# A change to a kernel

A Trainium2 kernel in Tile. Each change is traced through the code before it is run; then its result is given, and at the end why.

## The inputs

From the reference program:

~~~python
D_MODEL = 1024
BATCH = 1
SEQ = 256
DEPTH = 4
N_MIXERS = 3
HEAD_DIM = 64
ROT_DIM = HEAD_DIM // 4
ROPE_THETA = 500000.0
NORM_EPS = 1e-6
D_FF = 4 * D_MODEL
DIFF_HEADS = D_MODEL // (2 * HEAD_DIM)
DIFF_QK_WIDTH = DIFF_HEADS * 2 * HEAD_DIM
DIFF_V_DIM = 2 * HEAD_DIM
DIFF_IN = 2 * DIFF_QK_WIDTH + DIFF_HEADS * DIFF_V_DIM
DENSE_Q_BLOCK = 128
MOBA_HEADS = D_MODEL // HEAD_DIM
MOBA_BLOCK = 256
MOBA_TOPK = 3
MOBA_Q_CHUNK = 32
MOBA_IN = 3 * MOBA_HEADS * HEAD_DIM
SWA_HEADS = D_MODEL // HEAD_DIM
SWA_KV_HEADS = SWA_HEADS // 8
SWA_WINDOW = 128
SWA_Q_BLOCK = SWA_WINDOW
SWA_IN = (SWA_HEADS + 2 * SWA_KV_HEADS) * HEAD_DIM
N_DIFF = (DEPTH + 2) // 3
N_MOBA = (DEPTH + 1) // 3
N_SWA = DEPTH // 3
kernel_name = "hybrid_diff_moba_swa_sink_trunk"
_drawn_inputs = setup_inputs
def setup_inputs(seed: int = 0) -> dict:
    key = jax.random.key(seed)
    ks = jax.random.split(key, 24)
    f32 = jnp.float32
    nrm = lambda k, shape, scale: jax.random.normal(k, shape, f32) * scale
    x = jax.random.normal(ks[0], (BATCH, SEQ, D_MODEL), f32)
    positions = jnp.broadcast_to(jnp.arange(SEQ, dtype=jnp.int32)[None, :], (BATCH, SEQ))
    return {
        "x": x,
        "positions": positions,
        "attn_norm_g": 1.0 + nrm(ks[1], (DEPTH, D_MODEL), 0.02),
        "mlp_norm_g": 1.0 + nrm(ks[2], (DEPTH, D_MODEL), 0.02),
        "diff_w_in": nrm(ks[3], (N_DIFF, D_MODEL, DIFF_IN), D_MODEL ** -0.5),
        "diff_w_out": nrm(ks[4], (N_DIFF, DIFF_HEADS * DIFF_V_DIM, D_MODEL), (DIFF_HEADS * DIFF_V_DIM) ** -0.5),
        "diff_lam_q1": nrm(ks[5], (N_DIFF, HEAD_DIM), 0.1),
        "diff_lam_k1": nrm(ks[6], (N_DIFF, HEAD_DIM), 0.1),
        "diff_lam_q2": nrm(ks[7], (N_DIFF, HEAD_DIM), 0.1),
        "diff_lam_k2": nrm(ks[8], (N_DIFF, HEAD_DIM), 0.1),
        "diff_subln_g": 1.0 + nrm(ks[9], (N_DIFF, DIFF_V_DIM), 0.02),
        "moba_w_in": nrm(ks[10], (N_MOBA, D_MODEL, MOBA_IN), D_MODEL ** -0.5),
        "moba_w_out": nrm(ks[11], (N_MOBA, MOBA_HEADS * HEAD_DIM, D_MODEL), (MOBA_HEADS * HEAD_DIM) ** -0.5),
        "swa_w_in": nrm(ks[12], (N_SWA, D_MODEL, SWA_IN), D_MODEL ** -0.5),
        "swa_b_in": nrm(ks[13], (N_SWA, SWA_IN), 0.02),
        "swa_sinks": nrm(ks[14], (N_SWA, SWA_HEADS), 0.5),
        "swa_w_out": nrm(ks[15], (N_SWA, SWA_HEADS * HEAD_DIM, D_MODEL), (SWA_HEADS * HEAD_DIM) ** -0.5),
        "mlp_w_up": nrm(ks[16], (DEPTH, D_MODEL, D_FF), D_MODEL ** -0.5),
        "mlp_w_down": nrm(ks[17], (DEPTH, D_FF, D_MODEL), 0.5 * D_FF ** -0.5),
        "final_norm_g": 1.0 + nrm(ks[18], (D_MODEL,), 0.02),
    }
def setup_inputs(seed=0):
    import zlib
    import numpy as np
    out = dict(_drawn_inputs(seed))
    spreads = {}
    factors = {'mlp_norm_g': 3.19,
     'diff_subln_g': 3.591,
     'swa_b_in': 24.706,
     'swa_sinks': 20.581,
     'final_norm_g': 8.299}
    for name, (base, spread) in spreads.items():
        noise = np.random.default_rng([zlib.crc32(name.encode()), seed]).standard_normal(out[name].shape)
        drawn = base * np.exp(spread * noise) if base else spread * noise
        out[name] = __import__('jax').numpy.asarray(drawn.astype(out[name].dtype))
    for name, factor in factors.items():
        out[name] = (out[name] * factor).astype(out[name].dtype)
    return out
~~~

## The kernel

This version passes the check below.

~~~python
import math
from contextlib import ExitStack
import numpy as np
import concourse.bass as bass
import concourse.tile as tile
from concourse import mybir
from concourse._compat import with_exitstack
from concourse.masks import make_identity
F32 = mybir.dt.float32
F32R = mybir.dt.float32r
I32 = mybir.dt.int32
AF = mybir.ActivationFunctionType
OP = mybir.AluOpType
AX = mybir.AxisListType
P = 128
D = 1024
S = 256
NT = S // P
DEPTH = 4
FF = 4096
HD = 64
EPS = 1e-6
THETA = 500000.0
NEG = -1.0e38
LOOK = 3
def f(ap):
    return ap.bitcast(F32)
@with_exitstack
def trunk(ctx: ExitStack, tc: tile.TileContext, xT, positions, ang, mng, diff_w_in, diff_w_out,
          lq1, lk1, lq2, lk2, subg, moba_w_in, moba_w_out, swa_w_in, swa_b_in, swa_sinks,
          swa_w_out, w_up, w_down, fng, outT):
    nc = tc.nc
    V, A, G, T = nc.vector, nc.scalar, nc.gpsimd, nc.tensor
    cst = ctx.enter_context(tc.tile_pool(name="cst", bufs=1))
    sb = ctx.enter_context(tc.tile_pool(name="sb", bufs=2))
    ps = ctx.enter_context(tc.tile_pool(name="ps", bufs=4, space=bass.MemoryType.PSUM))
    def bank(tag, name):
        return ps.tile([P, 512], F32, tag=tag, name=name, bufs=4)
    todo, staged = [], []
    def piece(*loads):
        todo.append(loads)
    def stage():
        i = len(staged)
        raw = sb.tile([P, 2048], F32, tag="raw", name=f"raw{i}", bufs=3)
        for dst, src in todo[i]:
            nc.sync.dma_start(dst(raw), src)
        hi = sb.tile([P, 2048], F32R, tag="whi", name=f"whi{i}", bufs=4)
        lo = sb.tile([P, 2048], F32R, tag="wlo", name=f"wlo{i}", bufs=4)
        for h in range(2):
            s = slice(h * 1024, (h + 1) * 1024)
            A.activation(hi[:, s], raw[:, s], AF.Copy)
            V.tensor_tensor(lo[:, s], raw[:, s], f(hi[:, s]), op=OP.subtract)
        staged.append((hi, lo))
    used = [0]
    def take():
        i = used[0]
        used[0] += 1
        while len(staged) < min(len(todo), i + LOOK + 1):
            stage()
        return staged[i]
    def r3(n):
        return lambda t: t.rearrange("p (a b) -> p a b", a=n)
    def in_piece(w, kh, cols):
        wv = w.rearrange("(a p) c -> p a c", p=P)
        loads, at = [], 0
        for c0, n in cols:
            loads.append((
                lambda t, at=at, n=n: r3(4)(t)[:, :, at:at + n],
                wv[:, 4 * kh:4 * kh + 4, c0:c0 + n],
            ))
            at += n
        assert at == 512
        piece(*loads)
    def row_piece(w, g):
        piece((r3(2), w[256 * g:256 * g + 256, :].rearrange("(a p) c -> p a c", p=P)))
    def list_pieces():
        for i in range(DEPTH):
            mixer, slot = i % 3, i // 3
            if mixer == 2:
                wi = swa_w_in[slot]
                piece((r3(8), wi[:, 1024:1280].rearrange("(a p) c -> p a c", p=P)))
                for c in range(2):
                    for kh in range(2):
                        in_piece(wi, kh, [(256 * c, 256), (512 + 256 * c, 256)])
                wo = swa_w_out[slot].rearrange("(h b p) c -> h p b c", h=2, p=HD)
                for g in range(4):
                    piece(*[
                        (lambda t, h=h: r3(2)(t)[HD * h:HD * h + HD], wo[h, :, 2 * g:2 * g + 2, :])
                        for h in range(2)
                    ])
            else:
                wi = (diff_w_in if mixer == 0 else moba_w_in)[slot]
                for c in (0, "v", 1, 2, "v", 3):
                    for kh in range(2):
                        if c == "v":
                            v0 = 2048 + 512 * sum(1 for x in order_v if x == (i, 0))
                            in_piece(wi, kh, [(v0, 512)])
                        else:
                            in_piece(wi, kh, [(256 * c, 256), (1024 + 256 * c, 256)])
                    if c == "v":
                        order_v.append((i, 0))
                wo = (diff_w_out if mixer == 0 else moba_w_out)[slot]
                for g in range(4):
                    row_piece(wo, g)
            for g in range(16):
                piece((r3(8), w_up[i, :, 256 * g:256 * g + 256].rearrange("(a p) c -> p a c", p=P)))
                if g > 0:
                    row_piece(w_down[i], g - 1)
            row_piece(w_down[i], 15)
    order_v = []
    list_pieces()
    hT = [cst.tile([P, 512], F32, name=f"hT{j}") for j in range(4)]
    xv = xT.rearrange("(b p) t -> p b t", p=P)
    for j in range(4):
        nc.scalar.dma_start(r3(2)(hT[j]), xv[:, 2 * j:2 * j + 2, :])
    gn = cst.tile([P, 3 * DEPTH * 8], F32, name="gn")
    gv = gn[:, :].rearrange("p (k l b) -> p k l b", k=3, l=DEPTH)
    nc.scalar.dma_start(gv[:, 0], ang)
    nc.scalar.dma_start(gv[:, 1], mng)
    nc.scalar.dma_start(gv[:, 2, 0], fng)
    ident = cst.tile([P, P], F32, name="ident")
    make_identity(nc, ident)
    ones = cst.tile([P, 1], F32, name="ones")
    G.memset(ones, 1.0)
    causal = cst.tile([P, 3, P], F32, name="causal")
    band = cst.tile([P, 3, P], F32, name="band")
    for m in (causal, band):
        G.memset(m, 0.0)
        for j in (0, 2):
            G.affine_select(out=m[:, j, :], in_=m[:, j, :], compare_op=OP.is_ge, fill=NEG, base=0,
                            pattern=[[-1, P]], channel_multiplier=1)
    G.affine_select(out=band[:, 1, :], in_=band[:, 1, :], compare_op=OP.is_gt, fill=NEG, base=0,
                    pattern=[[1, P]], channel_multiplier=-1)
    def bcast(dram, n):
        return bass.AP(tensor=dram.tensor, offset=dram.offset, ap=[[0, P], [1, n]])
    posi = cst.tile([P, NT], I32, name="posi")
    nc.scalar.dma_start(posi, positions)
    posf = cst.tile([P, NT], F32, name="posf")
    V.tensor_copy(posf, posi)
    inv = np.float32(THETA) ** (-np.arange(0, 16, 2, dtype=np.float32) / np.float32(16))
    invt = cst.tile([P, NT, 8], F32, name="invt")
    for j in range(8):
        G.memset(invt[:, :, j:j + 1], float(inv[j]))
    an = cst.tile([P, NT, 8], F32, name="an")
    V.tensor_tensor(an, invt, posf[:, :, None].to_broadcast([P, NT, 8]), op=OP.mult)
    MAGIC = 12582912.0
    def nearest(src, period):
        q = cst.tile([P, NT, 8], F32, name="q")
        V.tensor_scalar(q, src, 1.0 / period, None, op0=OP.mult)
        V.tensor_scalar(q, q, MAGIC, None, op0=OP.add)
        V.tensor_scalar(q, q, -MAGIC, None, op0=OP.add)
        return q
    def cut(x, bits):
        m, e = math.frexp(x)
        return math.ldexp(math.floor(m * 2 ** bits), e - bits)
    big = 128.0 * math.pi
    n1 = nearest(an, big)
    rest = big
    for _ in range(3):
        c = cut(rest, 8)
        rest -= c
        V.scalar_tensor_tensor(an, n1, -c, an, op0=OP.mult, op1=OP.add)
    an_lo = cst.tile([P, NT, 8], F32, name="an_lo")
    V.tensor_scalar(an_lo, n1, -rest, None, op0=OP.mult)
    n2 = nearest(an, 2.0 * math.pi)
    rest = 2.0 * math.pi
    c = cut(rest, 16)
    rest -= c
    V.scalar_tensor_tensor(an, n2, -c, an, op0=OP.mult, op1=OP.add)
    V.scalar_tensor_tensor(an_lo, n2, -rest, an_lo, op0=OP.mult, op1=OP.add)
    V.tensor_tensor(an, an, an_lo, op=OP.add)
    PI = 3.1415925
    V.tensor_scalar(an, an, PI, -PI, op0=OP.min, op1=OP.max)
    cc = cst.tile([P, NT, 16], F32, name="cc")
    sn = cst.tile([P, NT, 8], F32, name="sn")
    nsn = cst.tile([P, NT, 8], F32, name="nsn")
    ab = cst.tile([P, NT, 8], F32, name="ab")
    V.scalar_tensor_tensor(ab, an, -1.0, an, op0=OP.mult, op1=OP.max)
    V.tensor_scalar(ab, ab, -1.0, math.pi / 2, op0=OP.mult, op1=OP.add)
    A.activation(sn, an, AF.Sin)
    A.activation(cc[:, :, 0:8], ab, AF.Sin)
    V.tensor_copy(cc[:, :, 8:16], cc[:, :, 0:8])
    V.tensor_scalar(nsn, sn, -1.0, None, op0=OP.mult)
    lam_init = [0.8 - 0.6 * math.exp(-0.3 * i) for i in (0, 3)]
    lv = cst.tile([P, 4, 2, HD], F32, name="lv")
    for j, t in enumerate((lq1, lk1, lq2, lk2)):
        nc.scalar.dma_start(lv[:, j], bass.AP(tensor=t.tensor, offset=t.offset, ap=[[0, P], [HD, 2], [1, HD]]))
    lp = cst.tile([P, 2, 2, HD], F32, name="lp")
    V.tensor_tensor(lp, lv[:, 0::2], lv[:, 1::2], op=OP.mult)
    ls = cst.tile([P, 2, 2], F32, name="ls")
    V.tensor_reduce(ls, lp, axis=AX.X, op=OP.add)
    A.activation(ls, ls, AF.Exp)
    nlam = cst.tile([P, 2], F32, name="nlam")
    V.tensor_tensor(nlam, ls[:, 1], ls[:, 0], op=OP.subtract)
    for s in range(2):
        V.tensor_scalar(nlam[:, s:s + 1], nlam[:, s:s + 1], -lam_init[s], None, op0=OP.add)
    sg = cst.tile([P, 2], F32, name="sg")
    nc.scalar.dma_start(sg, subg)
    for s in range(2):
        V.tensor_scalar(sg[:, s:s + 1], sg[:, s:s + 1], 1.0 - lam_init[s], None, op0=OP.mult)
    sink = cst.tile([P, 16], F32, name="sink")
    nc.scalar.dma_start(sink, bcast(swa_sinks, 16))
    nsink = cst.tile([P, 16], F32, name="nsink")
    V.tensor_scalar(nsink, sink, -1.0, None, op0=OP.mult)
    bias = cst.tile([P, 1280], F32, name="bias")
    nc.scalar.dma_start(bias, bcast(swa_b_in, 1280))
    def rsqrt(y, x, n):
        t = sb.tile([P, n], F32, tag=f"nw{n}", name="nw")
        V.tensor_scalar(y.bitcast(I32), x.bitcast(I32), -0.5, 1597463007.0, op0=OP.mult, op1=OP.add)
        for _ in range(3):
            V.tensor_tensor(t, y, y, op=OP.mult)
            V.scalar_tensor_tensor(t, t, -0.5, x, op0=OP.mult, op1=OP.mult)
            V.scalar_tensor_tensor(y, t, 1.5, y, op0=OP.add, op1=OP.mult)
    class Normed:
        pass
    def new_norm(gain):
        n = Normed()
        n.gain, n.hi, n.lo, n.acc = gain, [], [], None
        return n
    def norm_part(n, j):
        hi = sb.tile([P, 512], F32R, tag=f"hghi{j}", name=f"hghi{j}", bufs=1)
        lo = sb.tile([P, 512], F32R, tag=f"hglo{j}", name=f"hglo{j}", bufs=1)
        for b in range(2):
            s = slice(256 * b, 256 * b + 256)
            g = n.gain[:, 2 * j + b:2 * j + b + 1]
            A.activation(hi[:, s], hT[j][:, s], AF.Copy, scale=g)
            V.scalar_tensor_tensor(lo[:, s], hT[j][:, s], g, f(hi[:, s]), op0=OP.mult, op1=OP.subtract)
        n.hi.append(hi)
        n.lo.append(lo)
        norm_sum(n, j)
    def norm_sum(n, j):
        sq = sb.tile([P, 512], F32, tag="relu", name="sq")
        A.activation(sq, hT[j], AF.Square)
        if j == 0:
            n.acc = sq
        else:
            acc = sb.tile([P, 512], F32, tag="u", name="acc2")
            V.tensor_tensor(acc, n.acc, sq, op=OP.add)
            n.acc = acc
    def norm_factor(n):
        p = bank("wk", "p_sum")
        for t in range(NT):
            for b in range(2):
                T.matmul(p[:, t:t + 1], n.acc[:, 256 * b + P * t:256 * b + P * t + P], ones,
                         start=(b == 0), stop=(b == 1))
        x = sb.tile([P, NT], F32, tag="nx", name="nx")
        V.tensor_scalar(x, p[:, 0:NT], 1.0 / D, EPS, op0=OP.mult, op1=OP.add)
        r = sb.tile([P, NT], F32, tag="nr", name="nr")
        rsqrt(r, x, NT)
        return r
    def along(col):
        p = bank("wk", "p_row")
        for t in range(NT):
            T.matmul(p[:, P * t:P * t + P], col[:, t:t + 1].to_broadcast([P, P]), ident,
                     start=True, stop=True)
        row = sb.tile([P, S], F32, tag="row", name="row")
        V.tensor_copy(row, p[:, :S])
        return row
    def mm3(out, lh, ll, rh, rl, start, stop, **kw):
        T.matmul(out, lh, rh, start=start, stop=False, **kw)
        T.matmul(out, lh, rl, start=False, stop=False, **kw)
        T.matmul(out, ll, rh, start=False, stop=stop, **kw)
    def proj(n, widths):
        width, pieces = widths
        parts = [take() for _ in range(pieces)]
        kb = 8 // pieces
        out = []
        for t in range(NT):
            p = bank("acc", "p_in")
            for k in range(8):
                hi, lo = (r3(kb)(x)[:, k % kb, :] for x in parts[k // kb])
                s = slice(256 * (k % 2) + P * t, 256 * (k % 2) + P * t + P)
                ah, al = n.hi[k // 2][:, s], n.lo[k // 2][:, s]
                T.matmul(p[:, :width], ah, hi, start=(k == 0), stop=False)
                T.matmul(p[:, :width], ah, lo, start=False, stop=False)
                T.matmul(p[:, :width], al, hi, start=False, stop=(k == 7))
            out.append(p)
        return out
    def rope(x, nsub):
        ta = sb.tile([P, NT, nsub, 16], F32, tag="ropea", name="ropea")
        tb = sb.tile([P, NT, nsub, 16], F32, tag="ropeb", name="ropeb")
        V.tensor_tensor(ta, x[:, :, :, 0:16], cc[:, :, None, :].to_broadcast([P, NT, nsub, 16]), op=OP.mult)
        V.tensor_tensor(tb[:, :, :, 0:8], x[:, :, :, 8:16],
                        nsn[:, :, None, :].to_broadcast([P, NT, nsub, 8]), op=OP.mult)
        V.tensor_tensor(tb[:, :, :, 8:16], x[:, :, :, 0:8],
                        sn[:, :, None, :].to_broadcast([P, NT, nsub, 8]), op=OP.mult)
        V.tensor_tensor(x[:, :, :, 0:16], ta, tb, op=OP.add)
    def scores(q, k, mask, sinks):
        p = bank("wk", "p_s")
        T.matmul(p[:, 0:P], q(0), k(1), start=True, stop=True)
        T.matmul(p[:, P:3 * P], q(1), k(2), start=True, stop=True)
        ns = sb.tile([P, 3 * P], F32, tag="ns", name="ns", bufs=2)
        nm = sb.tile([P, NT], F32, tag="nm", name="nm", bufs=4)
        l = sb.tile([P, NT], F32, tag="l", name="l", bufs=4)
        e = sb.tile([P, 3 * P], F32, tag="e", name="e", bufs=4)
        mk = mask[:, :, :].rearrange("p a b -> p (a b)")
        for t in range(NT):
            s = slice(0, P) if t == 0 else slice(P, 3 * P)
            V.tensor_tensor_reduce(ns[:, s], p[:, s], mk[:, s], op0=OP.add, op1=OP.min, scale=-1.0,
                                   scalar=3.0e38 if sinks is None else sinks[1], accum_out=nm[:, t:t + 1])
            A.activation(e[:, s], ns[:, s], AF.Exp, bias=nm[:, t:t + 1], scale=-1.0, accum_out=l[:, t:t + 1])
        if sinks is not None:
            es = sb.tile([P, NT], F32, tag="es", name="es", bufs=2)
            A.activation(es, nm, AF.Exp, bias=sinks[0])
            V.tensor_tensor(l, l, es, op=OP.add)
        return e, l
    def transposed(e):
        p = bank("wk", "p_t")
        for j in range(3):
            T.transpose(p[:, P * j:P * j + P], e[:, P * j:P * j + P], ident)
        t = sb.tile([P, 3 * P], F32, tag="et", name="et", bufs=3)
        A.activation(t, p[:, :3 * P], AF.Copy)
        return t
    def times_v(o, et, v):
        T.matmul(o(0), et[:, 0:P], v(0), start=True, stop=True)
        T.matmul(o(1), et[:, P:2 * P], v(0), start=True, stop=False)
        T.matmul(o(1), et[:, 2 * P:3 * P], v(1), start=False, stop=True)
    pair = []
    def out_part(o, gain, b):
        p = bank("wk", "p_o")
        for t in range(NT):
            T.transpose(p[:, P * t:P * t + P], o[:, t, :], ident)
        if b % 2 == 0:
            pair[:] = [sb.tile([P, 512], F32R, tag=f"u{x}", name=f"o{x}", bufs=4) for x in "hl"]
        hi, lo = (x[:, S * (b % 2):S * (b % 2) + S] for x in pair)
        if gain is None:
            A.activation(hi, p[:, :S], AF.Copy)
            V.tensor_tensor(lo, p[:, :S], f(hi), op=OP.subtract)
        else:
            A.activation(hi, p[:, :S], AF.Copy, scale=gain)
            V.scalar_tensor_tensor(lo, p[:, :S], gain, f(hi), op0=OP.mult, op1=OP.subtract)
        return hi, lo
    def diff_block(slot, q, k, v, b):
        e, l = [], []
        for c in range(2):
            x, y = scores(lambda t, c=c: q(c, t), lambda n, c=c: k(c, n), causal, None)
            e.append(x)
            l.append(y)
        c2 = sb.tile([P, NT], F32, tag="c2", name="c2")
        V.reciprocal(c2, l[1])
        V.scalar_tensor_tensor(c2, c2, nlam[:, slot:slot + 1], l[0], op0=OP.mult, op1=OP.mult)
        for t in range(NT):
            s = slice(0, P) if t == 0 else slice(P, 3 * P)
            V.scalar_tensor_tensor(e[0][:, s], e[1][:, s], c2[:, t:t + 1], e[0][:, s], op0=OP.mult, op1=OP.add)
        et = transposed(e[0])
        p = bank("wk", "p_av")
        times_v(lambda t: p[:, P * t:P * t + P], et, v)
        ss = sb.tile([P, NT], F32, tag="ss", name="ss")
        junk = sb.tile([P, P], F32, tag="junk", name="junk")
        for t in range(NT):
            A.activation(junk, p[:, P * t:P * t + P], AF.Square, accum_out=ss[:, t:t + 1])
        rl = sb.tile([P, NT], F32, tag="rl", name="rl")
        V.reciprocal(rl, l[0])
        V.scalar_tensor_tensor(ss, ss, 1.0 / P, rl, op0=OP.mult, op1=OP.mult)
        V.tensor_tensor(ss, ss, rl, op=OP.mult)
        V.tensor_scalar(ss, ss, EPS, None, op0=OP.add)
        y = sb.tile([P, NT], F32, tag="ry", name="ry")
        rsqrt(y, ss, NT)
        V.tensor_tensor(y, y, rl, op=OP.mult)
        o = sb.tile([P, NT, P], F32, tag="o", name="o")
        for t in range(NT):
            A.activation(o[:, t, :], p[:, P * t:P * t + P], AF.Copy, scale=y[:, t:t + 1])
        return out_part(o, sg[:, slot:slot + 1], b)
    def head_block(q, k, v, mask, sinks, b):
        p = bank("wk", "p_av")
        pv = p[:, :2 * P].rearrange("p (t h e) -> p t h e", t=NT, h=2)
        rl = sb.tile([P, NT, 2], F32, tag="rl2", name="rl2")
        ets = []
        for c in range(2):
            e, l = scores(lambda t, c=c: q(c, t), lambda n, c=c: k(c, n), mask, None if sinks is None else sinks[c])
            V.reciprocal(rl[:, :, c], l)
            ets.append(transposed(e))
        for c in range(2):
            times_v(lambda t, c=c: pv[:, t, c, :], ets[c], lambda n, c=c: v(c, n))
        o = sb.tile([P, NT, P], F32, tag="o", name="o")
        V.tensor_tensor(o[:, :, :].rearrange("p t (h e) -> p t h e", h=2), pv,
                        rl[:, :, :, None].to_broadcast([P, NT, 2, HD]), op=OP.mult)
        return out_part(o, None, b)
    def turn(dst, src, t, blocks, scale):
        p = bank("wk", "p_qk")
        n = len(blocks)
        for j, blk in enumerate(blocks):
            T.transpose(p[:, P * j:P * j + P], blk, ident)
        for d, lo, hi, sc in dst:
            A.activation(d[:, :, P * t:P * t + P], p[:, P * lo:P * hi].rearrange("p (b m) -> p b m", m=P),
                         AF.Copy, scale=sc)
    def mixer_layer(i, n):
        mixer, slot = i % 3, i // 3
        r = norm_factor(n)
        parts = []
        if mixer == 2:
            p = proj(n, (256, 1))
            kv = sb.tile([P, NT, 256], F32, tag="kv", name="kv", bufs=1)
            for t in range(NT):
                V.scalar_tensor_tensor(kv[:, t, :], p[t][:, :256], r[:, t:t + 1], bias[:, 1024:1280],
                                       op0=OP.mult, op1=OP.add)
            rope(kv[:, :, 0:P].rearrange("p t (s e) -> p t s e", e=HD), 2)
            kT = sb.tile([P, 1, S], F32, tag="kTs", name="kTs", bufs=1)
            for t in range(NT):
                turn([(kT, 0, 1, 1.0)], None, t, [kv[:, t, 0:P]], None)
            for c in range(2):
                p = proj(n, (512, 2))
                qn = sb.tile([P, NT, 512], F32, tag="qn", name="qn")
                for t in range(NT):
                    for h in range(2):
                        s = slice(256 * h, 256 * h + 256)
                        o = qn[:, t, :].rearrange("p (b h e) -> p b h e", h=2, e=HD)[:, :, h, :]
                        bs = bias[:, 512 * h + 256 * c:512 * h + 256 * c + 256]
                        V.scalar_tensor_tensor(o, p[t][:, s].rearrange("p (b e) -> p b e", e=HD), r[:, t:t + 1],
                                               bs.rearrange("p (b e) -> p b e", e=HD), op0=OP.mult, op1=OP.add)
                rope(qn[:, :, :].rearrange("p t (s e) -> p t s e", e=HD), 8)
                qT = sb.tile([P, 4, S], F32, tag="qT", name="qTs")
                for t in range(NT):
                    turn([(qT, 0, 4, 0.125)], None, t, [qn[:, t, P * b:P * b + P] for b in range(4)], None)
                for b in range(4):
                    h = 4 * c + b
                    parts.append(head_block(
                        lambda s, t, b=b, qT=qT: qT[HD * s:HD * s + HD, b, P * t:P * t + P],
                        lambda s, m: kT[HD * s:HD * s + HD, 0, 0:P * m],
                        lambda s, m: kv[:, m, P + HD * s:P + HD * s + HD],
                        band,
                        [(sink[:, h + 8 * s:h + 8 * s + 1], nsink[:, h + 8 * s:h + 8 * s + 1]) for s in range(2)],
                        h,
                    ))
        else:
            v = sb.tile([P, NT, 1024], F32, tag="v", name="v", bufs=1)
            vdone = 0
            waiting = []
            for c in (0, "v", 1, 2, "v", 3):
                p = proj(n, (512, 2))
                if c == "v":
                    for t in range(NT):
                        A.activation(v[:, t, 512 * vdone:512 * vdone + 512], p[t], AF.Copy, scale=r[:, t:t + 1])
                    vdone += 1
                else:
                    qk = sb.tile([P, NT, 512], F32, tag="qn", name="qk")
                    for t in range(NT):
                        A.activation(qk[:, t, :], p[t], AF.Copy, scale=r[:, t:t + 1])
                    rope(qk[:, :, :].rearrange("p t (s e) -> p t s e", e=HD), 8)
                    qT = sb.tile([P, 2, S], F32, tag="qT", name="qT")
                    kT = sb.tile([P, 2, S], F32, tag="kT", name="kT")
                    for t in range(NT):
                        turn([(qT, 0, 2, 0.125), (kT, 2, 4, 1.0)], None, t,
                             [qk[:, t, P * b:P * b + P] for b in range(4)], None)
                    waiting.append((c, qT, kT))
                while waiting and waiting[0][0] < 2 * vdone:
                    c0, qT, kT = waiting.pop(0)
                    for b in range(2):
                        q = lambda s, t, b=b, qT=qT: qT[HD * s:HD * s + HD, b, P * t:P * t + P]
                        k = lambda s, m, b=b, kT=kT: kT[HD * s:HD * s + HD, b, 0:P * m]
                        h = 2 * c0 + b
                        if mixer == 0:
                            parts.append(diff_block(slot, q, k, lambda m, h=h: v[:, m, P * h:P * h + P], h))
                        else:
                            parts.append(head_block(
                                q, k, lambda s, m, h=h: v[:, m, P * h + HD * s:P * h + HD * s + HD], causal, None, h))
        return parts
    class Down:
        def __init__(self):
            self.banks = [bank("acc", f"p_d{j}") for j in range(4)]
        def add(self, ins, first, last):
            hi, lo = (r3(2)(x) for x in take())
            for j in range(4):
                for b in range(2):
                    d = 2 * j + b
                    for a in range(2):
                        ih, il = ins[a]
                        mm3(self.banks[j][:, 256 * b:256 * b + 256], hi[:, a, P * d:P * d + P],
                            lo[:, a, P * d:P * d + P], ih, il,
                            start=(first and a == 0 and b == 0), stop=(last and a == 1),
                            skip_group_check=True)
    def mlp(i, n):
        r = norm_factor(n)
        r2 = sb.tile([P, NT], F32, tag="r2", name="r2")
        V.tensor_tensor(r2, r, r, op=OP.mult)
        row = along(r2)
        down = Down()
        pend = None
        for g in range(16):
            hi, lo = (r3(8)(x) for x in take())
            p = bank("wk", "p_up")
            for b in range(2):
                for k in range(8):
                    s = slice(256 * (k % 2), 256 * (k % 2) + 256)
                    mm3(p[:, 256 * b:256 * b + 256], hi[:, k, P * b:P * b + P], lo[:, k, P * b:P * b + P],
                        n.hi[k // 2][:, s], n.lo[k // 2][:, s], start=(k == 0), stop=(k == 7))
            t = sb.tile([P, 512], F32, tag="relu", name="relu")
            A.activation(t, p, AF.Relu)
            u = sb.tile([P, 512], F32, tag="u", name="u")
            V.tensor_tensor(u, t, t, op=OP.mult)
            uh = sb.tile([P, 512], F32R, tag="uh", name="uh", bufs=4)
            ul = sb.tile([P, 512], F32R, tag="ul", name="ul", bufs=4)
            A.activation(uh, u, AF.Copy)
            V.tensor_tensor(ul, u, f(uh), op=OP.subtract)
            ins = [(uh[:, 256 * a:256 * a + 256], ul[:, 256 * a:256 * a + 256]) for a in range(2)]
            if g > 0:
                down.add(pend, g == 1, False)
            pend = ins
        down.add(pend, False, True)
        return down, row
    n = new_norm(gv[:, 0, 0, :])
    for j in range(4):
        norm_part(n, j)
    for i in range(DEPTH):
        parts = mixer_layer(i, n)
        out = Down()
        for g in range(4):
            out.add(parts[2 * g:2 * g + 2], g == 0, g == 3)
        n = new_norm(gv[:, 1, i, :])
        for j in range(4):
            V.tensor_tensor(hT[j], out.banks[j], hT[j], op=OP.add)
            norm_part(n, j)
        down, row = mlp(i, n)
        if i + 1 < DEPTH:
            n = new_norm(gv[:, 0, i + 1, :])
        else:
            n = new_norm(None)
        for j in range(4):
            t = sb.tile([P, 512], F32, tag="u", name="y")
            V.tensor_tensor(r3(2)(t), r3(2)(down.banks[j]), row[:, None, :].to_broadcast([P, 2, S]), op=OP.mult)
            V.tensor_tensor(hT[j], t, hT[j], op=OP.add)
            if i + 1 < DEPTH:
                norm_part(n, j)
            else:
                norm_sum(n, j)
    row = along(norm_factor(n))
    ov = outT.rearrange("(b p) t -> p b t", p=P)
    for j in range(4):
        t = sb.tile([P, 512], F32, tag="u", name="y")
        for b in range(2):
            s = slice(256 * b, 256 * b + 256)
            V.scalar_tensor_tensor(t[:, s], hT[j][:, s], gv[:, 2, 0, 2 * j + b:2 * j + b + 1], row,
                                   op0=OP.mult, op1=OP.mult)
        nc.sync.dma_start(ov[:, 2 * j:2 * j + 2, :], r3(2)(t))
def kernel(**inputs):
    import concourse.bacc as bacc
    from concourse.bass_utils import run_bass_kernel_spmd
    def arr(name):
        return np.asarray(inputs[name])
    def blocks(g):
        return np.ascontiguousarray(np.moveaxis(g.reshape(*g.shape[:-1], 8, P), -1, 0))
    given = {
        "xT": np.ascontiguousarray(arr("x")[0].T),
        "positions": np.ascontiguousarray(arr("positions")[0].reshape(NT, P).T),
        "ang": blocks(arr("attn_norm_g")),
        "mng": blocks(arr("mlp_norm_g")),
        "diff_w_in": arr("diff_w_in"),
        "diff_w_out": arr("diff_w_out"),
        "lq1": arr("diff_lam_q1"),
        "lk1": arr("diff_lam_k1"),
        "lq2": arr("diff_lam_q2"),
        "lk2": arr("diff_lam_k2"),
        "subg": np.ascontiguousarray(arr("diff_subln_g").T),
        "moba_w_in": arr("moba_w_in"),
        "moba_w_out": arr("moba_w_out"),
        "swa_w_in": arr("swa_w_in"),
        "swa_b_in": arr("swa_b_in"),
        "swa_sinks": arr("swa_sinks"),
        "swa_w_out": arr("swa_w_out"),
        "w_up": arr("mlp_w_up"),
        "w_down": arr("mlp_w_down"),
        "fng": blocks(arr("final_norm_g")),
    }
    nc = bacc.Bacc("TRN2", target_bir_lowering=False, num_devices=1)
    arrays, args = {}, []
    for name, a in given.items():
        a = np.ascontiguousarray(a)
        arrays[f"in_{name}"] = a
        args.append(nc.dram_tensor(f"in_{name}", a.shape, mybir.dt.from_np(a.dtype), kind="ExternalInput").ap())
    args.append(nc.dram_tensor("out_T", (D, S), F32, kind="ExternalOutput").ap())
    with tile.TileContext(nc) as tc:
        trunk(tc, *args)
    res = run_bass_kernel_spmd(nc, [arrays], core_ids=[0])
    return np.ascontiguousarray(res.results[0]["out_T"].T)[None]
~~~

## The check

Each version is built for the chip and then run in the instruction-level simulator with its race detector on. The run must end, and the outputs must be finite and agree with the reference within bounds. A version can fail by a data race, a semaphore race, a deadlock, NaN or inf, wrong values, a read of memory that it has not written, or a refusal by the build. The simulator fills memory that was never written with NaN and refuses most reads of bytes that still belong to an earlier tile. Tile gives a tile its slot at its first write; tiles of one tag take their slots in the order in which the code first writes them, while other ready work may be reordered; a deadlock over slots is found when the kernel is built. The race detector takes semaphore waits and drains, with what follows from them, as order. Queue order serves between TensorE's matmuls and transposes, except in the row-tile case below; on another engine it does not order a compute instruction's write after an earlier compute instruction's read, whatever the distance. It also counts as data races, when nothing orders them, two engines on one PSUM bank and 32-partition quadrant, reads included; two matmuls from different row tiles of one tiling mode into one bank and quadrant; and two Pool instructions in which different Q7 cores both read or both write the same 16 partitions, the cores being counted from each operand's start partition. A wait on an engine's compute instruction covers its earlier compute instructions. Most reads of SBUF or PSUM bytes last written under another tensor's name are refused, padding included.

## Change 1, to the kernel above

~~~diff
--- before.py
+++ after.py
@@ -90,7 +90,7 @@
                     ])
             else:
                 wi = (diff_w_in if mixer == 0 else moba_w_in)[slot]
-                for c in (0, "v", 1, 2, "v", 3):
+                for c in ("v", 0, 1, "v", 2, 3):
                     for kh in range(2):
                         if c == "v":
                             v0 = 2048 + 512 * sum(1 for x in order_v if x == (i, 0))
@@ -120,7 +120,7 @@
     nc.scalar.dma_start(gv[:, 2, 0], fng)
     ident = cst.tile([P, P], F32, name="ident")
     make_identity(nc, ident)
-    ones = cst.tile([P, 1], F32, name="ones")
+    ones = cst.tile([P, P], F32, name="ones")
     G.memset(ones, 1.0)
     causal = cst.tile([P, 3, P], F32, name="causal")
     band = cst.tile([P, 3, P], F32, name="band")
@@ -182,10 +182,10 @@
     V.tensor_copy(cc[:, :, 8:16], cc[:, :, 0:8])
     V.tensor_scalar(nsn, sn, -1.0, None, op0=OP.mult)
     lam_init = [0.8 - 0.6 * math.exp(-0.3 * i) for i in (0, 3)]
-    lv = cst.tile([P, 4, 2, HD], F32, name="lv")
+    lv = sb.tile([P, 4, 2, HD], F32, tag="o", name="lv")
     for j, t in enumerate((lq1, lk1, lq2, lk2)):
         nc.scalar.dma_start(lv[:, j], bass.AP(tensor=t.tensor, offset=t.offset, ap=[[0, P], [HD, 2], [1, HD]]))
-    lp = cst.tile([P, 2, 2, HD], F32, name="lp")
+    lp = sb.tile([P, 2, 2, HD], F32, tag="ropea", name="lp")
     V.tensor_tensor(lp, lv[:, 0::2], lv[:, 1::2], op=OP.mult)
     ls = cst.tile([P, 2, 2], F32, name="ls")
     V.tensor_reduce(ls, lp, axis=AX.X, op=OP.add)
@@ -202,10 +202,8 @@
     nc.scalar.dma_start(sink, bcast(swa_sinks, 16))
     nsink = cst.tile([P, 16], F32, name="nsink")
     V.tensor_scalar(nsink, sink, -1.0, None, op0=OP.mult)
-    bias = cst.tile([P, 1280], F32, name="bias")
-    nc.scalar.dma_start(bias, bcast(swa_b_in, 1280))
     def rsqrt(y, x, n):
-        t = sb.tile([P, n], F32, tag=f"nw{n}", name="nw")
+        t = sb.tile([P, n], F32, tag=f"nw{n}", name="nw", bufs=2 if n == NT else 1)
         V.tensor_scalar(y.bitcast(I32), x.bitcast(I32), -0.5, 1597463007.0, op0=OP.mult, op1=OP.add)
         for _ in range(3):
             V.tensor_tensor(t, y, y, op=OP.mult)
@@ -227,7 +225,6 @@
             V.scalar_tensor_tensor(lo[:, s], hT[j][:, s], g, f(hi[:, s]), op0=OP.mult, op1=OP.subtract)
         n.hi.append(hi)
         n.lo.append(lo)
-        norm_sum(n, j)
     def norm_sum(n, j):
         sq = sb.tile([P, 512], F32, tag="relu", name="sq")
         A.activation(sq, hT[j], AF.Square)
@@ -237,25 +234,25 @@
             acc = sb.tile([P, 512], F32, tag="u", name="acc2")
             V.tensor_tensor(acc, n.acc, sq, op=OP.add)
             n.acc = acc
+        if j == 3:
+            acc = sb.tile([P, S], F32, tag="rowx", name="acc3", bufs=1)
+            V.tensor_tensor(acc, n.acc[:, :S], n.acc[:, S:], op=OP.add)
+            n.acc = acc
     def norm_factor(n):
         p = bank("wk", "p_sum")
         for t in range(NT):
-            for b in range(2):
-                T.matmul(p[:, t:t + 1], n.acc[:, 256 * b + P * t:256 * b + P * t + P], ones,
-                         start=(b == 0), stop=(b == 1))
+            T.matmul(p[:, P * t:P * t + P], n.acc[:, P * t:P * t + P], ones, start=True, stop=True)
         x = sb.tile([P, NT], F32, tag="nx", name="nx")
-        V.tensor_scalar(x, p[:, 0:NT], 1.0 / D, EPS, op0=OP.mult, op1=OP.add)
+        V.tensor_scalar(x, p[:, :S].rearrange("p (t m) -> p t m", m=P)[:, :, 0], 1.0 / D, EPS, op0=OP.mult, op1=OP.add)
         r = sb.tile([P, NT], F32, tag="nr", name="nr")
         rsqrt(r, x, NT)
         return r
-    def along(col):
+    def mean_row(n):
         p = bank("wk", "p_row")
-        for t in range(NT):
-            T.matmul(p[:, P * t:P * t + P], col[:, t:t + 1].to_broadcast([P, P]), ident,
-                     start=True, stop=True)
-        row = sb.tile([P, S], F32, tag="row", name="row")
-        V.tensor_copy(row, p[:, :S])
-        return row
+        T.matmul(p[:, :S], ones, n.acc, start=True, stop=True)
+        x = sb.tile([P, S], F32, tag="rowx", name="rowx", bufs=1)
+        V.tensor_scalar(x, p[:, :S], 1.0 / D, EPS, op0=OP.mult, op1=OP.add)
+        return x
     def mm3(out, lh, ll, rh, rl, start, stop, **kw):
         T.matmul(out, lh, rh, start=start, stop=False, **kw)
         T.matmul(out, lh, rl, start=False, stop=False, **kw)
@@ -286,24 +283,32 @@
                         sn[:, :, None, :].to_broadcast([P, NT, nsub, 8]), op=OP.mult)
         V.tensor_tensor(x[:, :, :, 0:16], ta, tb, op=OP.add)
     def scores(q, k, mask, sinks):
-        p = bank("wk", "p_s")
-        T.matmul(p[:, 0:P], q(0), k(1), start=True, stop=True)
-        T.matmul(p[:, P:3 * P], q(1), k(2), start=True, stop=True)
-        ns = sb.tile([P, 3 * P], F32, tag="ns", name="ns", bufs=2)
-        nm = sb.tile([P, NT], F32, tag="nm", name="nm", bufs=4)
-        l = sb.tile([P, NT], F32, tag="l", name="l", bufs=4)
-        e = sb.tile([P, 3 * P], F32, tag="e", name="e", bufs=4)
-        mk = mask[:, :, :].rearrange("p a b -> p (a b)")
-        for t in range(NT):
-            s = slice(0, P) if t == 0 else slice(P, 3 * P)
-            V.tensor_tensor_reduce(ns[:, s], p[:, s], mk[:, s], op0=OP.add, op1=OP.min, scale=-1.0,
-                                   scalar=3.0e38 if sinks is None else sinks[1], accum_out=nm[:, t:t + 1])
-            A.activation(e[:, s], ns[:, s], AF.Exp, bias=nm[:, t:t + 1], scale=-1.0, accum_out=l[:, t:t + 1])
-        if sinks is not None:
-            es = sb.tile([P, NT], F32, tag="es", name="es", bufs=2)
-            A.activation(es, nm, AF.Exp, bias=sinks[0])
-            V.tensor_tensor(l, l, es, op=OP.add)
-        return e, l
+        p0, p1 = bank("wk", "p_s0"), bank("wk", "p_s1")
+        (qh, ql), (kh, kl) = q, k
+        for p, t, n in ((p0, 0, P), (p1, 1, S)):
+            o = p[:, :2 * n].rearrange("p (h m) -> p h m", h=2)
+            a = slice(P * t, P * t + P)
+            mm3(o, qh[:, a], ql[:, a], kh[:, :, :n], kl[:, :, :n], True, True)
+        out = []
+        for c in range(2):
+            ns = sb.tile([P, 3 * P], F32, tag="ns", name="ns", bufs=2)
+            nm = sb.tile([P, NT], F32, tag="nm", name="nm", bufs=4)
+            l = sb.tile([P, NT], F32, tag="l", name="l", bufs=6)
+            e = sb.tile([P, 3 * P], F32, tag="e", name="e", bufs=4)
+            mk = mask[:, :, :].rearrange("p a b -> p (a b)")
+            for t, p, n in ((0, p0, P), (1, p1, S)):
+                s = slice(0, P) if t == 0 else slice(P, 3 * P)
+                V.tensor_tensor_reduce(ns[:, s], p[:, n * c:n * c + n], mk[:, s], op0=OP.add, op1=OP.min,
+                                       scale=-1.0, scalar=3.0e38 if sinks is None else sinks[c][1],
+                                       accum_out=nm[:, t:t + 1])
+                A.activation(e[:, s], ns[:, s], AF.Exp, bias=nm[:, t:t + 1], scale=-1.0,
+                             accum_out=l[:, t:t + 1])
+            if sinks is not None:
+                es = sb.tile([P, NT], F32, tag="es", name="es", bufs=2)
+                A.activation(es, nm, AF.Exp, bias=sinks[c][0])
+                V.tensor_tensor(l, l, es, op=OP.add)
+            out.append((e, l))
+        return out
     def transposed(e):
         p = bank("wk", "p_t")
         for j in range(3):
@@ -315,6 +320,11 @@
         T.matmul(o(0), et[:, 0:P], v(0), start=True, stop=True)
         T.matmul(o(1), et[:, P:2 * P], v(0), start=True, stop=False)
         T.matmul(o(1), et[:, 2 * P:3 * P], v(1), start=False, stop=True)
+    kpad = [[cst.tile([P, 2, 2, S], F32R, name=f"kpad{x}{j}") for x in "hl"] for j in range(2)]
+    for j in range(2):
+        for x in range(2):
+            for h in range(2):
+                G.memset(f(kpad[j][x][HD * (1 - h):HD * (1 - h) + HD, :, h, :]), 0.0)
     pair = []
     def out_part(o, gain, b):
         p = bank("wk", "p_o")
@@ -330,25 +340,25 @@
             A.activation(hi, p[:, :S], AF.Copy, scale=gain)
             V.scalar_tensor_tensor(lo, p[:, :S], gain, f(hi), op0=OP.mult, op1=OP.subtract)
         return hi, lo
-    def diff_block(slot, q, k, v, b):
-        e, l = [], []
-        for c in range(2):
-            x, y = scores(lambda t, c=c: q(c, t), lambda n, c=c: k(c, n), causal, None)
-            e.append(x)
-            l.append(y)
+    def diff_block(parts, slot, q, k, v, b):
+        e, l = zip(*scores(q, k, causal, None))
         c2 = sb.tile([P, NT], F32, tag="c2", name="c2")
         V.reciprocal(c2, l[1])
         V.scalar_tensor_tensor(c2, c2, nlam[:, slot:slot + 1], l[0], op0=OP.mult, op1=OP.mult)
         for t in range(NT):
             s = slice(0, P) if t == 0 else slice(P, 3 * P)
             V.scalar_tensor_tensor(e[0][:, s], e[1][:, s], c2[:, t:t + 1], e[0][:, s], op0=OP.mult, op1=OP.add)
+        yield
         et = transposed(e[0])
+        yield
         p = bank("wk", "p_av")
         times_v(lambda t: p[:, P * t:P * t + P], et, v)
         ss = sb.tile([P, NT], F32, tag="ss", name="ss")
-        junk = sb.tile([P, P], F32, tag="junk", name="junk")
+        o = sb.tile([P, NT, P], F32, tag="o", name="o")
+        A.activation(o, p[:, :S].rearrange("p (t m) -> p t m", m=P), AF.Copy)
+        junk = sb.tile([P, P], F32, tag="junk", name="junk", bufs=1)
         for t in range(NT):
-            A.activation(junk, p[:, P * t:P * t + P], AF.Square, accum_out=ss[:, t:t + 1])
+            A.activation(junk, o[:, t], AF.Square, accum_out=ss[:, t:t + 1])
         rl = sb.tile([P, NT], F32, tag="rl", name="rl")
         V.reciprocal(rl, l[0])
         V.scalar_tensor_tensor(ss, ss, 1.0 / P, rl, op0=OP.mult, op1=OP.mult)
@@ -357,47 +367,64 @@
         y = sb.tile([P, NT], F32, tag="ry", name="ry")
         rsqrt(y, ss, NT)
         V.tensor_tensor(y, y, rl, op=OP.mult)
+        for t in range(NT):
+            V.tensor_scalar(o[:, t], o[:, t], y[:, t:t + 1], None, op0=OP.mult)
+        yield
+        parts.append(out_part(o, sg[:, slot:slot + 1], b))
+    def head_block(parts, q, k, v, mask, sinks, b):
+        rl = sb.tile([P, NT, 2], F32, tag="rl2", name="rl2")
+        es, ls = zip(*scores(q, k, mask, sinks))
+        for c in range(2):
+            V.reciprocal(rl[:, :, c], ls[c])
+        yield
+        ets = [transposed(e) for e in es]
+        yield
+        p = bank("wk", "p_av")
+        for c in range(2):
+            times_v(lambda t, c=c: p[:, S * t + P * c:S * t + P * c + P], ets[c], v)
         o = sb.tile([P, NT, P], F32, tag="o", name="o")
-        for t in range(NT):
-            A.activation(o[:, t, :], p[:, P * t:P * t + P], AF.Copy, scale=y[:, t:t + 1])
-        return out_part(o, sg[:, slot:slot + 1], b)
-    def head_block(q, k, v, mask, sinks, b):
-        p = bank("wk", "p_av")
-        pv = p[:, :2 * P].rearrange("p (t h e) -> p t h e", t=NT, h=2)
-        rl = sb.tile([P, NT, 2], F32, tag="rl2", name="rl2")
-        ets = []
+        pv = p[:, :].rearrange("p (t x) -> p t x", t=NT)
         for c in range(2):
-            e, l = scores(lambda t, c=c: q(c, t), lambda n, c=c: k(c, n), mask, None if sinks is None else sinks[c])
-            V.reciprocal(rl[:, :, c], l)
-            ets.append(transposed(e))
-        for c in range(2):
-            times_v(lambda t, c=c: pv[:, t, c, :], ets[c], lambda n, c=c: v(c, n))
-        o = sb.tile([P, NT, P], F32, tag="o", name="o")
-        V.tensor_tensor(o[:, :, :].rearrange("p t (h e) -> p t h e", h=2), pv,
-                        rl[:, :, :, None].to_broadcast([P, NT, 2, HD]), op=OP.mult)
-        return out_part(o, None, b)
-    def turn(dst, src, t, blocks, scale):
+            s = slice(HD * c, HD * c + HD)
+            V.tensor_tensor(o[:, :, s], pv[:, :, (P + HD) * c:(P + HD) * c + HD],
+                            rl[:, :, c:c + 1].to_broadcast([P, NT, HD]), op=OP.mult)
+        yield
+        parts.append(out_part(o, None, b))
+    line = []
+    def step(block=None):
+        line[:] = [x for x in line + ([block] if block is not None else []) if next(x, 0) is None]
+    def turn(src, n):
         p = bank("wk", "p_qk")
-        n = len(blocks)
-        for j, blk in enumerate(blocks):
-            T.transpose(p[:, P * j:P * j + P], blk, ident)
-        for d, lo, hi, sc in dst:
-            A.activation(d[:, :, P * t:P * t + P], p[:, P * lo:P * hi].rearrange("p (b m) -> p b m", m=P),
-                         AF.Copy, scale=sc)
+        for b in range(n):
+            for t in range(NT):
+                at = S * b + P * t
+                T.transpose(p[:, at:at + P], src(b, t), ident)
+        return p[:, :S * n].rearrange("p (b m) -> p b m", m=S)
+    def put_q(p):
+        q = [sb.tile([P, 2, S], F32R, tag=f"q{x}", name=f"q{x}") for x in "hl"]
+        A.activation(q[0], p, AF.Copy, scale=0.125)
+        V.scalar_tensor_tensor(q[1], p, 0.125, f(q[0]), op0=OP.mult, op1=OP.subtract)
+        return q
+    def put_k(k, p, n):
+        for h in range(2):
+            s = slice(HD * h, HD * h + HD)
+            A.activation(k[0][s, :n, h, :], p[s], AF.Copy)
+            V.tensor_tensor(k[1][s, :n, h, :], p[s], f(k[0][s, :n, h, :]), op=OP.subtract)
     def mixer_layer(i, n):
         mixer, slot = i % 3, i // 3
         r = norm_factor(n)
         parts = []
         if mixer == 2:
+            bias = sb.tile([P, 2048], F32, tag="v", name="bias", bufs=1)
+            nc.scalar.dma_start(bias[:, :1280], bcast(swa_b_in, 1280))
             p = proj(n, (256, 1))
-            kv = sb.tile([P, NT, 256], F32, tag="kv", name="kv", bufs=1)
+            kv = bias[:, 1280:1792].rearrange("p (t c) -> p t c", t=NT)
             for t in range(NT):
                 V.scalar_tensor_tensor(kv[:, t, :], p[t][:, :256], r[:, t:t + 1], bias[:, 1024:1280],
                                        op0=OP.mult, op1=OP.add)
             rope(kv[:, :, 0:P].rearrange("p t (s e) -> p t s e", e=HD), 2)
-            kT = sb.tile([P, 1, S], F32, tag="kTs", name="kTs", bufs=1)
-            for t in range(NT):
-                turn([(kT, 0, 1, 1.0)], None, t, [kv[:, t, 0:P]], None)
+            put_k(kpad[0], turn(lambda b, t: kv[:, t, 0:P], 1), 1)
+            kT = [x[:, 0] for x in kpad[0]]
             for c in range(2):
                 p = proj(n, (512, 2))
                 qn = sb.tile([P, NT, 512], F32, tag="qn", name="qn")
@@ -409,16 +436,12 @@
                         V.scalar_tensor_tensor(o, p[t][:, s].rearrange("p (b e) -> p b e", e=HD), r[:, t:t + 1],
                                                bs.rearrange("p (b e) -> p b e", e=HD), op0=OP.mult, op1=OP.add)
                 rope(qn[:, :, :].rearrange("p t (s e) -> p t s e", e=HD), 8)
-                qT = sb.tile([P, 4, S], F32, tag="qT", name="qTs")
-                for t in range(NT):
-                    turn([(qT, 0, 4, 0.125)], None, t, [qn[:, t, P * b:P * b + P] for b in range(4)], None)
                 for b in range(4):
+                    if b % 2 == 0:
+                        qT = put_q(turn(lambda j, t, b=b: qn[:, t, P * (b + j):P * (b + j) + P], 2))
                     h = 4 * c + b
-                    parts.append(head_block(
-                        lambda s, t, b=b, qT=qT: qT[HD * s:HD * s + HD, b, P * t:P * t + P],
-                        lambda s, m: kT[HD * s:HD * s + HD, 0, 0:P * m],
-                        lambda s, m: kv[:, m, P + HD * s:P + HD * s + HD],
-                        band,
+                    step(head_block(
+                        parts, [x[:, b % 2] for x in qT], kT, lambda m: kv[:, m, P:2 * P], band,
                         [(sink[:, h + 8 * s:h + 8 * s + 1], nsink[:, h + 8 * s:h + 8 * s + 1]) for s in range(2)],
                         h,
                     ))
@@ -426,7 +449,7 @@
             v = sb.tile([P, NT, 1024], F32, tag="v", name="v", bufs=1)
             vdone = 0
             waiting = []
-            for c in (0, "v", 1, 2, "v", 3):
+            for c in ("v", 0, 1, "v", 2, 3):
                 p = proj(n, (512, 2))
                 if c == "v":
                     for t in range(NT):
@@ -437,23 +460,22 @@
                     for t in range(NT):
                         A.activation(qk[:, t, :], p[t], AF.Copy, scale=r[:, t:t + 1])
                     rope(qk[:, :, :].rearrange("p t (s e) -> p t s e", e=HD), 8)
-                    qT = sb.tile([P, 2, S], F32, tag="qT", name="qT")
-                    kT = sb.tile([P, 2, S], F32, tag="kT", name="kT")
-                    for t in range(NT):
-                        turn([(qT, 0, 2, 0.125), (kT, 2, 4, 1.0)], None, t,
-                             [qk[:, t, P * b:P * b + P] for b in range(4)], None)
+                    qT = put_q(turn(lambda j, t: qk[:, t, P * j:P * j + P], 2))
+                    kT = kpad[c % 2]
+                    put_k(kT, turn(lambda j, t: qk[:, t, P * (2 + j):P * (2 + j) + P], 2), 2)
                     waiting.append((c, qT, kT))
                 while waiting and waiting[0][0] < 2 * vdone:
                     c0, qT, kT = waiting.pop(0)
                     for b in range(2):
-                        q = lambda s, t, b=b, qT=qT: qT[HD * s:HD * s + HD, b, P * t:P * t + P]
-                        k = lambda s, m, b=b, kT=kT: kT[HD * s:HD * s + HD, b, 0:P * m]
+                        q, k = [x[:, b] for x in qT], [x[:, b] for x in kT]
                         h = 2 * c0 + b
+                        vh = lambda m, h=h: v[:, m, P * h:P * h + P]
                         if mixer == 0:
-                            parts.append(diff_block(slot, q, k, lambda m, h=h: v[:, m, P * h:P * h + P], h))
+                            step(diff_block(parts, slot, q, k, vh, h))
                         else:
-                            parts.append(head_block(
-                                q, k, lambda s, m, h=h: v[:, m, P * h + HD * s:P * h + HD * s + HD], causal, None, h))
+                            step(head_block(parts, q, k, vh, causal, None, h))
+        while line:
+            step()
         return parts
     class Down:
         def __init__(self):
@@ -470,10 +492,6 @@
                             start=(first and a == 0 and b == 0), stop=(last and a == 1),
                             skip_group_check=True)
     def mlp(i, n):
-        r = norm_factor(n)
-        r2 = sb.tile([P, NT], F32, tag="r2", name="r2")
-        V.tensor_tensor(r2, r, r, op=OP.mult)
-        row = along(r2)
         down = Down()
         pend = None
         for g in range(16):
@@ -496,11 +514,17 @@
             if g > 0:
                 down.add(pend, g == 1, False)
             pend = ins
+            if g == 1:
+                x = mean_row(n)
+                row = sb.tile([P, S], F32, tag="row", name="row", bufs=1)
+                V.reciprocal(row, x)
         down.add(pend, False, True)
         return down, row
     n = new_norm(gv[:, 0, 0, :])
     for j in range(4):
         norm_part(n, j)
+    for j in range(4):
+        norm_sum(n, j)
     for i in range(DEPTH):
         parts = mixer_layer(i, n)
         out = Down()
@@ -510,6 +534,8 @@
         for j in range(4):
             V.tensor_tensor(hT[j], out.banks[j], hT[j], op=OP.add)
             norm_part(n, j)
+        for j in range(4):
+            norm_sum(n, j)
         down, row = mlp(i, n)
         if i + 1 < DEPTH:
             n = new_norm(gv[:, 0, i + 1, :])
@@ -521,9 +547,11 @@
             V.tensor_tensor(hT[j], t, hT[j], op=OP.add)
             if i + 1 < DEPTH:
                 norm_part(n, j)
-            else:
-                norm_sum(n, j)
-    row = along(norm_factor(n))
+        for j in range(4):
+            norm_sum(n, j)
+    x = mean_row(n)
+    row = sb.tile([P, S], F32, tag="row", name="row", bufs=1)
+    rsqrt(row, x, S)
     ov = outT.rearrange("(b p) t -> p b t", p=P)
     for j in range(4):
         t = sb.tile([P, 512], F32, tag="u", name="y")
~~~

### Trace

1. The hunks in order.
- Piece list: diff/MoBA order becomes `("v", 0, 1, "v", 2, 3)`.
- `ones` becomes [P, P]; `lv` moves to tag "o", `lp` to "ropea"; the constant `bias` goes; `rsqrt` scratch has one slot for n = 256.
- `norm_sum` leaves `norm_part`; at j == 3 it folds into `acc3` (tag "rowx", one slot). `norm_factor` uses one matmul per t; `along` becomes `mean_row`.
- `scores` handles both sub-heads with F32R hi/lo operands in two "wk" banks; "l" gets 6 slots; four `kpad` tiles are zeroed on Pool.
- `diff_block` and `head_block` become generators driven by `step`; `turn` is rewritten, and `put_q` and `put_k` are new. SWA `bias` and `kv` share tag "v".
- `mlp` computes `row` at g == 1; the tail calls `norm_sum`, `mean_row` and `rsqrt`.

2. Weight order. `list_pieces` and `mixer_layer` now use the same tuple. `order_v` is empty at the first "v", so v0 = 2048; it holds one entry at the second, so v0 = 2560. With vdone = 1 the test `waiting[0][0] < 2 * vdone` runs c = 0 and 1, and with vdone = 2 it runs c = 2 and 3. The heads come out as 0..7.

3. Norm sums. Does an accumulator lose its slot? sq0 is read at j = 1; each `acc2` ("u", 2 slots) is read by the next, and the last by `acc3`. `norm_factor` gives out[token, m] = sum over d of acc, and column 0 is read as [P, 2]. In `mean_row` the matmul reads `n.acc`, which sits in the one "rowx" slot; x then takes the slot at `V.tensor_scalar(x, p[:, :S], ...)`. That instruction reads p, so it already needs the matmul that last reads `acc3`. x is freed by `V.reciprocal(row, x)`, and the next `acc3` comes later. No cycle forms.

4. MLP scale. Before, row was r*r with r = rsqrt(mean + EPS); now it is 1/(mean + EPS), the same quantity. The one "row" slot is last read in the previous layer's closing loop, ahead of the next g == 1. At the tail `rsqrt(row, x, S)` gets [P, 256] tiles and its own "nw256" scratch. In the final layer `new_norm(None)` only meets `norm_sum` and, at the tail, `mean_row`, and neither reads the gain.

5. Scores. `turn` puts block b, token tile t at 256b + 128t, at most 512 columns, one bank. `put_k` writes partitions 64h..64h+63 at index h, and the memsets write partitions 64(1-h).. at index h, so every element of [P, 2, 2, S] has a writer and later `put_k` calls leave the zeros alone. The product over 128 partitions with half of K zero is the 64-wide product per sub-head. Outputs are [P, 2, 128] in p0 and [P, 2, 256] in p1, 512 fp32 filling a bank. The slice `p[:, n * c:n * c + n]` matches mask widths 128 and 256. All operands now start at partition 0, so no two row tiles meet in a bank.

6. Generator slots. At step s the order is out_part(s-3), av(s-2), transpose(s-1), scores(s).
- "l": 6 slots reach back to block s-3, last read no later than its av stage at step s-1.
- "e": 4 slots reach back to block s-2, transposed at s-1.
- "rl2": 2 slots reach back to s-2, read by av(s-2) earlier in this same step.
- "et": 3 slots; block s-1's second tile reuses s-2's first, read by av(s-2) just before.
- "o": written at av, read first thing in the next step.
- "uh"/"ul": four pairs for eight parts, `pair` renewed on even b, and out_part runs with b ascending.
`while line: step()` drains everything before `out.add`. A finished generator returns 0 from `next(x, 0)` and is dropped. Each step's bank users come in an order that frees "wk" banks without needing a later one.

7. head_block PSUM. o(t, c) is p[:, 256t+128c : +128], holding both heads' V. c = 0 reads columns 0:64 and c = 1 reads 192:256, which is the second half of its own block. Each accumulating pair is issued back to back, so the next `start=True` clears bits only after the earlier sums finish; the Trainium skill's PSUM page says the clear touches bits, not data. That closes it.

8. SWA. `bias` is DMA-written in 0:1280, `kv` in 1280:1792, both under one tile; nothing beyond 1792 is read. Its "v" slot is freed by layer 1's drained heads. Layer 3's `v` follows all kv reads. Sink pairs reach `scores` as `sinks[c]`. Head mapping h and h+8 is unchanged.

9. PSUM readers. In `put_k` ScalarE reads p[s], then VectorE reads the same with the hi it just received. ScalarE at h = 1 may meet VectorE at h = 0, in other quadrants, and Tile serialises same-bank pairs anyway. Each VectorE instruction has one PSUM tensor.

10. Space. cst: hT 8192, gn 384, ident 512, ones 512, masks 3072, small tiles 864, kpad 16384: 29920. sb: raw/whi/wlo 90112, hg 16384, relu+u 8192, nx/nr/nw2 192, nw256+rowx+row 3072, rope 4096, ns 3072, nm+l+es 384, e 6144, et 4608, uh+ul 16384, c2/ss/rl/ry 256, junk 512, o 4096, rl2 64, q 8192, v 8192, qn 8192: 182144. The sum is 212064, against 208 KiB = 212992. It fits by 928 bytes, if the usable figure, which the Trainium skill's SBUF page gives as about 208 KiB, is exact.

11. Pool memsets. `G.memset(f(kpad[j][x][HD * (1 - h)...]))` starts at partition 64 for h = 0. Counted from the start partition, core 0 writes partitions 64-79, which core 4 writes in the full-height `invt` memsets just before. Do these collide? The bytes are disjoint and no data dependency forces a wait, so by the check's wording on partitions this pair could count. Whether Tile adds an order for it is not in the printed lines. This stays open.

12. The memset writes an F32 view of an F32R tile. Zero is exact in either format. Whether the builder asks every F32R operand to be produced as F32R is not visible either.

13. Weighing. Values, slots and banks trace clean. The riskiest accesses are the offset Pool memsets of step 11, with the 928-byte margin and the F32 view behind them. The `kpad` bytes themselves are complete through the memsets plus `put_k`, with dependencies that Tile tracks. The forecast is a pass; a data race from step 11 is the likeliest alternative.

Verdict before the run: it passes the check (chance of passing: 64 in 100).

### Result

The version passed the check.

## Why change 1 passed

A near version was refused by the build:

~~~text
ValueError: Not enough space for pool "sb" with 179.375 kb per partition, max_allocated=0 in MemoryType.SB. There was 178.625 kb per partition left
  Pool allocated at kernel.py:35
  line 600, in kernel: trunk(tc, *args)
~~~

From that version to this one:

~~~diff
--- before.py
+++ after.py
@@ -236,5 +236,5 @@
             n.acc = acc
         if j == 3:
-            acc = sb.tile([P, S], F32, tag="acc3", name="acc3", bufs=1)
+            acc = sb.tile([P, S], F32, tag="rowx", name="acc3", bufs=1)
             V.tensor_tensor(acc, n.acc[:, :S], n.acc[:, S:], op=OP.add)
             n.acc = acc
@@ -357,5 +357,5 @@
         o = sb.tile([P, NT, P], F32, tag="o", name="o")
         A.activation(o, p[:, :S].rearrange("p (t m) -> p t m", m=P), AF.Copy)
-        junk = sb.tile([P, P], F32, tag="junk", name="junk")
+        junk = sb.tile([P, P], F32, tag="junk", name="junk", bufs=1)
         for t in range(NT):
             A.activation(junk, o[:, t], AF.Square, accum_out=ss[:, t:t + 1])
~~~

Space is where it could most easily have broken. The near version's message gives pool "sb" 179.375 kb against 178.625 kb left, an overrun of 0.75 kb, or 768 bytes. Two lines differ. `tag="rowx", name="acc3", bufs=1` removes a separate 1024-byte slot; `name="junk", bufs=1` removes one of two 512-byte slots. Together they save 1536 bytes, so "sb" becomes 177.875 kb, or 182144 bytes, and fits with 768 to spare. The first line alone would fit (178.375 kb); the second alone would not (178.875 kb). Both single edits are not run. The deciding rule, that the pool must fit the space left, comes from the message.

Sharing a slot could have traded the refusal for a deadlock. It does not: in `mean_row`, `T.matmul(p[:, :S], ones, n.acc, ...)` reads acc3, and `V.tensor_scalar(x, p[:, :S], ...)`, the first write of x, reads that matmul's result. The old tile's last reader therefore comes before the new tile's first write. `V.reciprocal(row, x)`, or `rsqrt(row, x, S)` at the tail, then ends x's use. `junk` is written only by ScalarE's Square and never read back; the output that matters is `accum_out`.

On a chip. No chip run of this version is shown, and a pass in the simulator leaves that open.

The trace in hindsight. The forecast was right. Steps 3 and 10 decided it: the shared "rowx" slot cannot deadlock, and the sb total of 182144 bytes is exactly the 177.875 kb that the message implies. Step 10 is false in "It fits by 928 bytes": 178.625 kb is 182912 bytes, so 768 remain; step 13 repeats the 928. Step 2 is loose in "`order_v` is empty": that holds only in layer 0, and in layers 1 and 3 v0 is still right because the sum counts only entries equal to (i, 0). Its total of 29920 for cst, set against 208 KiB, leaves 160 bytes too many; the printed lines do not say where those go. Step 11 rested on Tile's unseen ordering. The result shows that no race was reported for the offset Pool memsets, so by the check's rule something ordered them. Step 12's doubt is settled for these memsets: the build accepted their F32 view of the F32R tiles.

To carry over. When a change adds tiles to a nearly full SBUF pool, add up slots times largest tile per tag in bytes; where two tiles are made to share one slot, check that the old tile's last reader precedes the new tile's first write.
